# A change to a kernel

A Trainium2 kernel in Tile. Each change is traced through the code before it is run; then its result is given, and at the end why.

## The inputs

From the reference program:

~~~python
D_MODEL = 2048
BATCH = 1
SEQ = 256
DEPTH = 2
D_MIX = D_MODEL
GLA_HEADS = 4
GLA_DV = D_MIX // 2 // GLA_HEADS
GLA_DK = GLA_DV // 2
GLA_GATE_RANK = 16
GLA_TAU = 16.0
GLA_CHUNK = 64
RET_HEADS = 4
RET_DV = D_MIX // 2 // RET_HEADS
RET_DK = RET_DV
RET_CHUNK = 64
ROPE_BASE = 10000.0
D_FF = 4 * D_MODEL
EPS = 1e-6
MAX_POS_OFFSET = 1024
GLA_QK = GLA_HEADS * GLA_DK
GLA_V = GLA_HEADS * GLA_DV
RET_QK = RET_HEADS * RET_DK
RET_V = RET_HEADS * RET_DV
D_IN_PROJ = 2 * GLA_QK + 2 * GLA_V + GLA_GATE_RANK + 2 * RET_QK + 2 * RET_V
kernel_name = "hybrid_gla_retention_sqrelu"
_drawn_inputs = setup_inputs
def setup_inputs(seed: int = 0) -> dict:
    key = jax.random.key(seed)
    ks = jax.random.split(key, 16)
    f32 = jnp.float32
    x = jax.random.normal(ks[0], (BATCH, SEQ, D_MODEL), f32)
    offsets = jax.random.randint(ks[1], (BATCH, 1), 0, MAX_POS_OFFSET, dtype=jnp.int32)
    positions = offsets + jnp.arange(SEQ, dtype=jnp.int32)[None, :]
    def gain(k, n):
        return 1.0 + 0.02 * jax.random.normal(k, (DEPTH, n), f32)
    return {
        "x": x,
        "positions": positions,
        "attn_norm": gain(ks[2], D_MODEL),
        "w_in": jax.random.normal(ks[3], (DEPTH, D_MODEL, D_IN_PROJ), f32) * D_MODEL ** -0.5,
        "gla_gate_up": jax.random.normal(ks[4], (DEPTH, GLA_GATE_RANK, GLA_QK), f32) * GLA_GATE_RANK ** -0.5,
        "gla_gate_bias": 0.1 * jax.random.normal(ks[5], (DEPTH, GLA_QK), f32),
        "gla_out_norm": gain(ks[6], GLA_V),
        "ret_norm_gain": gain(ks[7], RET_V),
        "ret_norm_bias": 0.02 * jax.random.normal(ks[8], (DEPTH, RET_V), f32),
        "w_out": jax.random.normal(ks[9], (DEPTH, D_MIX, D_MODEL), f32) * D_MIX ** -0.5,
        "mlp_norm": gain(ks[10], D_MODEL),
        "w_up": jax.random.normal(ks[11], (DEPTH, D_MODEL, D_FF), f32) * D_MODEL ** -0.5,
        "w_down": jax.random.normal(ks[12], (DEPTH, D_FF, D_MODEL), f32) * D_FF ** -0.5,
        "final_norm": 1.0 + 0.02 * jax.random.normal(ks[13], (D_MODEL,), f32),
    }
def setup_inputs(seed=0):
    import zlib
    import numpy as np
    out = dict(_drawn_inputs(seed))
    spreads = {}
    factors = {'gla_out_norm': 16.832,
     'ret_norm_gain': 17.141,
     'ret_norm_bias': 17.105,
     'final_norm': 21.565,
     'mlp_norm': 4.134}
    for name, (base, spread) in spreads.items():
        noise = np.random.default_rng([zlib.crc32(name.encode()), seed]).standard_normal(out[name].shape)
        drawn = base * np.exp(spread * noise) if base else spread * noise
        out[name] = __import__('jax').numpy.asarray(drawn.astype(out[name].dtype))
    for name, factor in factors.items():
        out[name] = (out[name] * factor).astype(out[name].dtype)
    return out
~~~

## The kernel

This version passes the check below.

~~~python
from contextlib import ExitStack
import numpy as np
import concourse.bass as bass
import concourse.tile as tile
from concourse import mybir
from concourse._compat import with_exitstack
F32 = mybir.dt.float32
F32R = mybir.dt.float32r
I32 = mybir.dt.int32
AF = mybir.ActivationFunctionType
ALU = mybir.AluOpType
PSUM = bass.MemoryType.PSUM
P = 128
D = 2048
S = 256
DEPTH = 2
KT = D // P
NT = S // P
H = 4
DV = 256
GDK = 128
RANK = 16
CH = 64
DFF = 4 * D
FB = 16
NFB = DFF // P // FB
EPS = 1e-6
VS = DV + RANK
GLA_Q, GLA_K, GLA_V, GLA_G = 0, 512, 1024, 2048
GLA_R = 3072
RET_Q, RET_K, RET_V, RET_G = 3088, 4112, 5136, 6160
def w_in_plan():
    def v(g, h):
        return [("v", g, "v", h, (GLA_V if g == "g" else RET_V) + h * DV)]
    def gate(g, h):
        o = (GLA_G if g == "g" else RET_G) + h * DV
        return [("t", g, f"g{i}", h, o + i * P) for i in range(2)]
    def gla(h):
        return [("t", "g", "k0", h, GLA_K + h * GDK), ("t", "g", "q0", h, GLA_Q + h * GDK)]
    def ret(h):
        return [("t", "r", f"{n}{i}", h, o + h * DV + i * P) for n, o in (("k", RET_K), ("q", RET_Q))
                for i in range(2)]
    plan = gate("g", 0) + gate("g", 1) + v("g", 0) + gate("g", 2) + gla(0)
    plan += v("g", 1) + gla(1) + v("g", 2) + gla(2) + gate("g", 3) + v("g", 3) + gla(3)
    for h in range(2):
        plan += gate("r", h) + v("r", h) + ret(h)
    plan += v("r", 2) + ret(2) + v("r", 3) + ret(3) + gate("r", 2) + gate("r", 3)
    return plan
NFIRST = 4
C_DM, C_TRI, C_ID, C_MSK, C_ONE, C_N = 0, 1024, 1152, 1280, 1536, 1537
N_ATT, N_MLP, N_FIN, N_GLA, N_RG, N_RB, N_INV, N_N = 0, 32, 64, 80, 96, 112, 128, 129
TWO_PI = 2.0 * np.pi
PI1 = 6.28125
PI2 = float(np.float32(np.round((TWO_PI - PI1) * 2**21) / 2**21))
PI3 = float(np.float32(TWO_PI - PI1 - PI2))
PI_F = float(np.nextafter(np.float32(np.pi), np.float32(0)))
MAGIC = 12582912.0
def constants():
    c = np.zeros((P, C_N), np.float32)
    p = np.arange(P)[:, None]
    i = np.arange(S)[None, :]
    for h in range(H):
        lg = np.float64(np.log1p(-(np.float32(2.0) ** np.float32(-5 - h)), dtype=np.float32))
        m = np.where(i >= p, np.exp(lg * np.maximum(i - p, 0)), 0.0) / 16.0
        c[:, C_DM + h * S:C_DM + (h + 1) * S] = m
    j = np.arange(P)[None, :]
    c[:, C_TRI:C_TRI + P] = np.where((p <= j) & (p // CH == j // CH), 1.0 / 16.0, 0.0)
    c[:, C_ID:C_ID + P] = np.eye(P)
    c[:, C_ONE] = 1.0
    c[:, C_MSK:C_MSK + S] = i >= p
    return c
@with_exitstack
def hybrid_kernel(ctx: ExitStack, tc: tile.TileContext, xT, positions, w_first, w_in_t, w_in_v, w_in_v0,
                  w_out, w_up, w_down, gate_up, norms, consts, out):
    nc = tc.nc
    pool = lambda name, bufs, **kw: ctx.enter_context(tc.tile_pool(name=name, bufs=bufs, **kw))
    cp = pool("const", 1)
    rawp = pool("raw", 3)
    hip = pool("hi", 4)
    lop = pool("lo", 4)
    zp = pool("z", 33)
    tp = pool("tmp", 12)
    hp = pool("head", 14)
    mp = pool("mix", 2)
    sp = pool("small", 4)
    accp = pool("acc", 4, space=PSUM)
    mxp = pool("mx", 4, space=PSUM)
    V, A, G, T = nc.vector, nc.scalar, nc.gpsimd, nc.tensor
    x = cp.tile([P, KT, S], F32, name="x")
    cst = cp.tile([P, C_N], F32, name="cst")
    nrm = cp.tile([P, N_N], F32, name="nrm")
    nc.scalar.dma_start(out=nrm, in_=norms)
    pos = tp.tile([P, S], F32, tag="t", name="pos").bitcast(I32)
    nc.scalar.dma_start(out=pos, in_=positions.broadcast_to([P, S]))
    wup = cp.tile([RANK + 1, DEPTH, H * GDK], F32, name="wup")
    dm = lambda h: cst[:, C_DM + h * S:C_DM + (h + 1) * S]
    tri = cst[:, C_TRI:C_TRI + P]
    ident = cst[:, C_ID:C_ID + P]
    ones = cst[:, C_ONE:C_ONE + 1]
    msk = cst[:, C_MSK:C_MSK + S].bitcast(I32)
    def tmp(name):
        return tp.tile([P, S], F32, tag="t", name=name)
    def head(name, n=S):
        return hp.tile([P, S], F32, tag="h", name=name)[:, :n]
    def tt(out, a, b, op, e=None):
        return (e or V).tensor_tensor(out=out, in0=a, in1=b, op=op)
    def stt(out, a, s, b, op0, op1):
        return V.scalar_tensor_tensor(out=out, in0=a, scalar=s, in1=b, op0=op0, op1=op1)
    cos = cp.tile([P, S], F32, name="cos")
    sin = cp.tile([P, S], F32, name="sin")
    def rotary_angles():
        ang = tmp("ang")
        rnd = tmp("rnd")
        V.tensor_copy(out=ang, in_=pos)
        V.tensor_scalar(out=ang, in0=ang, scalar1=nrm[:, N_INV:N_INV + 1], scalar2=None, op0=ALU.mult)
        V.tensor_scalar(out=rnd, in0=ang, scalar1=1.0 / TWO_PI, scalar2=MAGIC, op0=ALU.mult, op1=ALU.add)
        V.tensor_scalar(out=rnd, in0=rnd, scalar1=MAGIC, scalar2=None, op0=ALU.subtract)
        for c in (PI1, PI2, PI3):
            stt(ang, rnd, -c, ang, ALU.mult, ALU.add)
        V.tensor_scalar(out=ang, in0=ang, scalar1=PI_F, scalar2=-PI_F, op0=ALU.min, op1=ALU.max)
        return ang
    def rotary_tables(ang):
        half_pi = cp.tile([P, 1], F32, name="half_pi")
        V.memset(half_pi, float(np.pi / 2))
        mag = tmp("mag")
        A.activation(out=mag, in_=ang, func=AF.Abs)
        A.activation(out=sin, in_=ang, func=AF.Sin)
        A.activation(out=cos, in_=mag, func=AF.Sin, bias=half_pi[:, 0:1], scale=-1.0)
        nc.scalar.preload_act_table_set("natural_log_exp_and_others")
    def load(src, n):
        raw = rawp.tile([P, 8 * VS], F32, tag="raw", name="raw")
        nc.sync.dma_start(out=raw[:, :n], in_=src)
        return raw[:, :n]
    def split(raw):
        n = raw.shape[1]
        hi = hip.tile([P, 4 * VS], F32R, tag="hi", name="hi")
        lo = lop.tile([P, 4 * VS], F32R, tag="lo", name="lo")
        A.copy(out=hi[:, :n], in_=raw)
        tt(lo[:, :n], raw, hi[:, :n].bitcast(F32), ALU.subtract)
        return hi, lo
    def mat(src, zs):
        acc = accp.tile([P, 512], F32, tag="acc", name="acc")
        raw = load(src, 2 * 8 * P)
        for u in range(2):
            hi, lo = split(raw[:, u * 8 * P:(u + 1) * 8 * P])
            for kk in range(8):
                k = 8 * u + kk
                ks = slice(kk * P, (kk + 1) * P)
                T.matmul(acc, hi[:, ks], zs[k], start=(k == 0), stop=False)
                T.matmul(acc[:, :S], lo[:, ks], zs[k][:, :S], start=False, stop=(k == KT - 1))
        return acc
    def total(acc):
        r = tmp("right")
        A.copy(out=r, in_=acc[:, S:])
        a = tmp("sum")
        tt(a, acc[:, :S], r, ALU.add)
        return a
    def ztile():
        return zp.tile([P, 2 * S], F32R, tag="z", name="z")
    def to_z(src):
        z = ztile()
        A.copy(out=z[:, :S], in_=src)
        tt(z[:, S:], src, z[:, :S].bitcast(F32), ALU.subtract)
        return z
    def rsqrt(v, n, y):
        t = sp.tile([P, 4], F32, tag="rs_t", name="rs_t")
        V.tensor_scalar(out=t[:, :n].bitcast(I32), in0=v.bitcast(I32), scalar1=1, scalar2=None,
                        op0=ALU.logical_shift_right)
        V.tensor_scalar(out=y[:, :n].bitcast(I32), in0=t[:, :n].bitcast(I32), scalar1=-1.0,
                        scalar2=float(0x5F3759DF), op0=ALU.mult, op1=ALU.add)
        for _ in range(3):
            tt(t[:, :n], y[:, :n], y[:, :n], ALU.mult)
            stt(t[:, :n], t[:, :n], -0.5, v, ALU.mult, ALU.mult)
            stt(y[:, :n], t[:, :n], 1.5, y[:, :n], ALU.add, ALU.mult)
    class Norm:
        def __init__(self, col):
            self.col, self.acc, self.z, self.R = col, None, [], None
        def scaled(self, k):
            g = nrm[:, self.col + k:self.col + k + 1]
            z = ztile()
            A.activation(out=z[:, :S], in_=x[:, k, :], func=AF.Copy, scale=g)
            stt(z[:, S:], x[:, k, :], g, z[:, :S].bitcast(F32), ALU.mult, ALU.subtract)
            self.z.append(z)
        def square(self, k):
            sq = tmp("sq")
            A.activation(out=sq, in_=x[:, k, :], func=AF.Square)
            if self.acc is None:
                self.acc = sq
            else:
                acc = tmp("sqacc")
                tt(acc, self.acc, sq, ALU.add)
                self.acc = acc
        def add(self, k):
            if self.col is not None:
                self.scaled(k)
            self.square(k)
        def scale(self):
            ps = mxp.tile([P, 512], F32, tag="mx", name="ps_r")
            n = self.acc.shape[1] // S
            for t in range(NT):
                for i in range(n):
                    c = i * S + t * P
                    T.matmul(ps[:, t:t + 1], self.acc[:, c:c + P], ones, start=(i == 0), stop=(i == n - 1))
            v = sp.tile([P, NT], F32, tag="rv", name="rv")
            V.tensor_scalar(out=v, in0=ps[:, :NT], scalar1=1.0 / D, scalar2=EPS, op0=ALU.mult, op1=ALU.add)
            r = cp.tile([P, NT], F32, tag="r_tok", name="r_tok", bufs=2)
            rsqrt(v, NT, r)
            self.r = r
        def spread(self):
            ps = mxp.tile([P, 512], F32, tag="mx", name="ps_R")
            for t in range(NT):
                T.matmul(ps[:, t * P:(t + 1) * P], self.r[:, t:t + 1].broadcast_to([P, P]), ident,
                         start=True, stop=True)
            R = cp.tile([P, S], F32, tag="R", name="R", bufs=2)
            A.copy(out=R, in_=ps[:, :S])
            self.R = R
    pending, now = [], [0]
    def after(n, fn, *args):
        pending.append((now[0] + n, fn, args))
    def step():
        now[0] += 1
        for p in [p for p in pending if p[0] <= now[0]]:
            pending.remove(p)
            p[1](*p[2])
    def add_squares(acc, sq):
        G.tensor_tensor(out=acc, in0=acc, in1=sq, op=ALU.add)
    s_sb = [(cp.tile([P, S], F32, name=f"s0_{i}"), cp.tile([P, P], F32, name=f"s1_{i}")) for i in range(2)]
    for a, b in s_sb:
        G.memset(a, 0.0)
        G.memset(b, 0.0)
    def load_x(a, b):
        nc.sync.dma_start(out=x[:, a:b, :], in_=xT[:, a:b, :])
    norm = Norm(N_ATT)
    first = [accp.tile([P, 512], F32, tag="acc", name="acc") for _ in range(NFIRST)]
    sqs = mp.tile([P, 4 * S], F32, tag="sqs", name="sqs", bufs=1)
    norm.acc = sqs
    load_x(0, 2)
    raws = [load(w_first[0], 8 * P)]
    load_x(2, 4)
    for i in range(8):
        if i + 1 < 8:
            raws.append(load(w_first[i + 1], 8 * P))
        if i % 2 == 1 and i < 7:
            load_x(2 * i + 2, 2 * i + 6)
        if i == 3:
            nc.scalar.dma_start(out=cst, in_=consts)
            nc.scalar.dma_start(out=wup, in_=gate_up)
        for k in (2 * i, 2 * i + 1):
            norm.scaled(k)
        hi, lo = split(raws[i])
        for kk in range(2):
            k = 2 * i + kk
            for m in range(NFIRST):
                ks = slice((kk * NFIRST + m) * P, (kk * NFIRST + m + 1) * P)
                T.matmul(first[m], hi[:, ks], norm.z[k], start=(k == 0), stop=False)
                T.matmul(first[m][:, :S], lo[:, ks], norm.z[k][:, :S], start=False, stop=(k == KT - 1))
        if i % 2 == 1:
            q = i // 2
            sq = sqs if q == 0 else mp.tile([P, 4 * S], F32, tag="sq4", name="sq4", bufs=1)
            A.activation(out=sq.rearrange("p (k s) -> p k s", k=4), in_=x[:, 4 * q:4 * q + 4, :], func=AF.Square)
            if q:
                add_squares(sqs, sq)
        if i == 1:
            ang = rotary_angles()
    rotary_tables(ang)
    ti = 0
    for l in range(DEPTH):
        z_att = norm.z
        mix = [None] * KT
        st = {}
        now[0] = 0
        cosR = mp.tile([P, S], F32, tag="cosR", name="cosR", bufs=1)
        sinR = mp.tile([P, S], F32, tag="sinR", name="sinR", bufs=1)
        late = []
        def with_R(fn, *args):
            if norm.R is None:
                late.append((fn, args))
            else:
                fn(*args)
        def spread():
            norm.spread()
            tt(cosR, cos, norm.R, ALU.mult)
            tt(sinR, sin, norm.R, ALU.mult)
            for fn, args in late:
                fn(*args)
        def values(g, h):
            n = VS if (g, h) == ("g", 0) else DV
            ps = [mxp.tile([P, 512], F32, tag="mx", name=f"ps_v{t}") for t in range(NT)]
            for half in range(2):
                if n == VS:
                    src = w_in_v0[l, half]
                else:
                    src = w_in_v[l, (h - 1) if g == "g" else (H - 1 + h), half]
                raw = load(src, 8 * n)
                for u in range(2):
                    hi, lo = split(raw[:, u * 4 * n:(u + 1) * 4 * n])
                    for kk in range(4):
                        k = 8 * half + 4 * u + kk
                        ks = slice(kk * n, (kk + 1) * n)
                        for t in range(NT):
                            zh = z_att[k][:, t * P:(t + 1) * P]
                            zl = z_att[k][:, S + t * P:S + (t + 1) * P]
                            T.matmul(ps[t][:, :n], zh, hi[:, ks], start=(k == 0), stop=False)
                            T.matmul(ps[t][:, :n], zh, lo[:, ks], start=False, stop=False)
                            T.matmul(ps[t][:, :n], zl, hi[:, ks], start=False, stop=(k == KT - 1))
                if half == 0:
                    step()
            if n == VS:
                gr = sp.tile([P, NT, RANK], F32, tag="gr", name="gr", bufs=1)
                for t in range(NT):
                    A.activation(out=gr[:, t, :], in_=ps[t][:, DV:VS], func=AF.Copy, scale=norm.r[:, t:t + 1])
                after(1, gates_t, gr)
            v = mp.tile([P, NT, DV], F32, tag="v", name="v", bufs=2)
            for t in range(NT):
                A.activation(out=v[:, t, :], in_=ps[t][:, :DV], func=AF.Copy, scale=norm.r[:, t:t + 1])
            st[g, h]["v"] = v
        def gates_t(gr):
            grT = head("grT")[:RANK + 1, :]
            V.memset(grT, 1.0)
            pt = mxp.tile([P, 512], F32, tag="mx", name="ps_gr")
            for t in range(NT):
                T.transpose(pt[:RANK, t * P:(t + 1) * P], gr[:, t, :], ident)
            V.tensor_copy(out=grT[:RANK, :], in_=pt[:RANK, :S])
            after(1, gates, grT)
        def gates(grT):
            la = []
            for t in range(NT):
                pz = mxp.tile([P, 512], F32, tag="mx", name="ps_z")
                T.matmul(pz, grT[:, t * P:(t + 1) * P], wup[:, l, :], start=True, stop=True)
                a = mp.tile([P, 512], F32, tag="la", name="la", bufs=2)
                for i in range(2):
                    cs = slice(i * S, (i + 1) * S)
                    e = tmp("ge")
                    A.activation(out=e, in_=pz[:, cs], func=AF.Abs)
                    A.activation(out=e, in_=e, func=AF.Exp, scale=-1.0)
                    A.activation(out=e, in_=e, func=AF.Ln, bias=1.0)
                    stt(a[:, cs], pz[:, cs], 0.0, e, ALU.min, ALU.subtract)
                la.append(a)
            st["la"] = la
        def silu_gate(g, h, a):
            gt = tmp("g")
            tt(gt, a, norm.R, ALU.mult)
            e = tmp("ge")
            A.activation(out=e, in_=gt, func=AF.Exp, scale=-1.0)
            V.tensor_scalar(out=e, in0=e, scalar1=1.0, scalar2=None, op0=ALU.add)
            V.reciprocal(out=e, in_=e)
            sg = head("sg")
            tt(sg, gt, e, ALU.mult)
            st[g, h]["sg"].append(sg)
        def gla_decay(h):
            pb = mxp.tile([P, 512], F32, tag="mx", name="ps_b")
            for t in range(NT):
                T.matmul(pb[:, t * P:(t + 1) * P], st["la"][t][:, h * GDK:(h + 1) * GDK], tri, start=True, stop=True)
            bl = sp.tile([P, 4], F32, tag="bl", name="bl")
            V.tensor_copy(out=bl, in_=pb[:, CH - 1:S:CH])
            eb = head("eb")
            enb = head("enb")
            et = head("et", 3 * CH)
            A.activation(out=eb, in_=pb[:, :S], func=AF.Exp)
            A.activation(out=enb, in_=pb[:, :S], func=AF.Exp, scale=-1.0)
            for c in range(3):
                A.activation(out=et[:, c * CH:(c + 1) * CH], in_=pb[:, c * CH:(c + 1) * CH], func=AF.Exp,
                             scale=-1.0, bias=bl[:, c:c + 1])
            st["g", h].update(eb=eb, enb=enb, et=et)
        def gla_k(h, a):
            d = st["g", h]
            kr = tmp("kr")
            tt(kr, a, norm.R, ALU.mult)
            d["kd"] = head("kd")
            d["kt"] = head("kt", 3 * CH)
            tt(d["kd"], kr, d["enb"], ALU.mult)
            tt(d["kt"], kr[:, :3 * CH], d["et"], ALU.mult)
        def gla_q(h, a):
            d = st["g", h]
            eb = d["eb"]
            qr = tmp("qr")
            tt(qr, a, norm.R, ALU.mult)
            qd = head("qd")
            stt(qd, qr, GDK ** -0.5, eb, ALU.mult, ALU.mult)
            qx = head("qx", 3 * CH)
            d1 = eb[:, 2 * CH - 1:2 * CH]
            d2 = eb[:, 3 * CH - 1:3 * CH]
            V.tensor_scalar(out=qx[:, :CH], in0=qd[:, 2 * CH:3 * CH], scalar1=d1, scalar2=None, op0=ALU.mult)
            V.tensor_scalar(out=qx[:, 2 * CH:], in0=qd[:, 3 * CH:], scalar1=d2, scalar2=None, op0=ALU.mult)
            V.tensor_scalar(out=qx[:, CH:2 * CH], in0=qx[:, 2 * CH:], scalar1=d1, scalar2=None, op0=ALU.mult)
            d.update(qd=qd, qx=qx)
        def gla_scores(h):
            d = st["g", h]
            kd, kt, qd, qx = d["kd"], d["kt"], d["qd"], d["qx"]
            ps = mxp.tile([P, 512], F32, tag="mx", name="ps_s")
            def mm(rows, cols, k, q):
                T.matmul(ps[rows, cols], k, q, start=True, stop=True)
            up, dn, c = slice(0, CH), slice(CH, P), lambda a, b: slice(a * CH, b * CH)
            mm(slice(0, P), c(0, 2), kd[:, :P], qd[:, :P])
            mm(up, c(1, 2), kt[:, c(0, 1)], qd[:, c(1, 2)])
            mm(up, c(2, 4), kt[:, c(0, 1)], qx[:, c(0, 2)])
            mm(dn, c(2, 3), kt[:, c(1, 2)], qd[:, c(2, 3)])
            mm(dn, c(3, 4), kt[:, c(1, 2)], qx[:, c(2, 3)])
            mm(slice(0, P), c(4, 6), kd[:, P:], qd[:, P:])
            mm(up, c(5, 6), kt[:, c(2, 3)], qd[:, c(3, 4)])
            s0, s1 = s_sb[h % 2]
            V.copy_predicated(out=s0, mask=msk, data=ps[:, :S])
            V.copy_predicated(out=s1, mask=msk[:, :P], data=ps[:, S:S + P])
            d["s"] = (s0, s1)
        def rotate(a, b):
            u, w = tmp("u"), tmp("w")
            o = [head("rot0"), head("rot1")]
            tt(o[0], a, cosR, ALU.mult)
            tt(u, b, sinR, ALU.mult)
            tt(o[0], o[0], u, ALU.subtract)
            tt(o[1], b, cosR, ALU.mult)
            tt(w, a, sinR, ALU.mult)
            tt(o[1], o[1], w, ALU.add)
            return o
        def ret_scores(h):
            d = st["r", h]
            k, q = d["k"], d["q"]
            ps = mxp.tile([P, 512], F32, tag="mx", name="ps_s")
            for i in range(2):
                T.matmul(ps[:, :S], k[i][:, :P], q[i], start=(i == 0), stop=(i == 1))
            for i in range(2):
                T.matmul(ps[:, S:S + P], k[i][:, P:], q[i][:, P:], start=(i == 0), stop=(i == 1))
            s0, s1 = head("s0"), head("s1", P)
            tt(s0, ps[:, :S], dm(h), ALU.mult)
            tt(s1, ps[:, S:S + P], dm(h)[:, :P], ALU.mult)
            d["s"] = (s0, s1)
        def head_out(g, h):
            d = st[g, h]
            (s0, s1), v = d["s"], d["v"]
            po = mxp.tile([P, NT, DV], F32, tag="mx", name="ps_o")
            T.matmul(po[:, 0, :], s0[:, :P], v[:, 0, :], start=True, stop=True)
            T.matmul(po[:, 1, :], s0[:, P:], v[:, 0, :], start=True, stop=False)
            T.matmul(po[:, 1, :], s1, v[:, 1, :], start=False, stop=True)
            mv = sp.tile([P, NT, 2], F32, tag="mv", name="mv")
            for t in range(NT):
                bs = sp.tile([P, 6], F32, tag="bs", name="bs")
                V.bn_stats(out=bs, in_=po[:, t, :])
                V.bn_aggr(out=mv[:, t, :], in_=bs)
            ms = sp.tile([P, NT], F32, tag="ms", name="ms")
            if g == "g":
                tt(ms, mv[:, :, 0], mv[:, :, 0], ALU.mult)
                stt(ms, ms, EPS, mv[:, :, 1], ALU.add, ALU.add)
            else:
                V.tensor_scalar(out=ms, in0=mv[:, :, 1], scalar1=EPS, scalar2=None, op0=ALU.add)
            y = sp.tile([P, NT], F32, tag="rs_y", name="rs_y")
            rsqrt(ms, NT, y)
            on = [head("on0"), head("on1")]
            for t in range(NT):
                if g == "g":
                    V.tensor_scalar(out=on[t], in0=po[:, t, :], scalar1=y[:, t:t + 1], scalar2=None, op0=ALU.mult)
                else:
                    V.tensor_scalar(out=on[t], in0=po[:, t, :], scalar1=mv[:, t, 0:1],
                                    scalar2=y[:, t:t + 1], op0=ALU.subtract, op1=ALU.mult)
            d["on"] = on
        def head_mix(g, h):
            d = st[g, h]
            pt = mxp.tile([P, 2, S], F32, tag="mx", name="ps_t")
            for i in range(2):
                for t in range(NT):
                    T.transpose(pt[:, i, t * P:(t + 1) * P], d["on"][t][:, i * P:(i + 1) * P], ident)
            for i in range(2):
                f = l * 8 + 2 * h + i
                m = tmp("m")
                col = (N_GLA if g == "g" else N_RG) + f
                stt(m, pt[:, i, :], nrm[:, col:col + 1], d["sg"][i], ALU.mult, ALU.mult)
                if g == "r":
                    m2 = tmp("m2")
                    stt(m2, d["sg"][i], nrm[:, N_RB + f:N_RB + f + 1], m, ALU.mult, ALU.add)
                    m = m2
                mix[(0 if g == "g" else 8) + 2 * h + i] = to_z(m)
        plan = w_in_plan()
        for n, (what, g, part, h, _) in enumerate(plan):
            d = st.setdefault((g, h), {"sg": []})
            if what == "v":
                values(g, h)
            else:
                if l == 0 and n < NFIRST:
                    acc = first[n]
                else:
                    acc = mat(w_in_t[ti], z_att)
                    ti += 1
                if part == "k0" and g == "g":
                    gla_decay(h)
                a = total(acc)
                if part[0] == "g":
                    with_R(silu_gate, g, h, a)
                    if g == "r" and h >= H - 2 and part == "g1":
                        after(0, head_mix, g, h)
                elif g == "g":
                    if part == "k0":
                        gla_k(h, a)
                    else:
                        gla_q(h, a)
                        after(1, gla_scores, h)
                        after(2, head_out, g, h)
                        after(4, head_mix, g, h)
                else:
                    d.setdefault("ab", []).append(a)
                    if part[1] == "1":
                        d[part[0]] = rotate(*d.pop("ab"))
                    if part == "q1":
                        after(1, ret_scores, h)
                        after(2, head_out, g, h)
                        if h < H - 2:
                            after(4, head_mix, g, h)
            n0 = NFIRST - 1 if l == 0 else 0
            if n == n0:
                norm.scale()
            if n == n0 + 1:
                spread()
            step()
        def residual(acc, m):
            tt(x[:, m, :], x[:, m, :], acc[:, :S], ALU.add)
            tt(x[:, m, :], x[:, m, :], acc[:, S:], ALU.add)
        norm = Norm(N_MLP + l * KT)
        for m in range(KT):
            acc = mat(w_out[l, m], mix)
            residual(acc, m)
            norm.add(m)
            step()
        after(1, norm.scale)
        after(2, norm.spread)
        nxt = Norm(N_ATT + (l + 1) * KT if l + 1 < DEPTH else None)
        late = []
        def up(a, us, f):
            if norm.R is None:
                late.append((a, us, f))
                return
            while late:
                up(*late.pop(0))
            g = tmp("ug")
            tt(g, a, norm.R, ALU.mult)
            u = tmp("uu")
            stt(u, g, 0.0, g, ALU.max, ALU.mult)
            us[f] = to_z(u)
        for b in range(NFB):
            us = [None] * FB
            for f in range(FB):
                acc = mat(w_up[l, b * FB + f], norm.z)
                a = total(acc)
                step()
                up(a, us, f)
            for m in range(KT):
                acc = mat(w_down[l, b, m], us)
                residual(acc, m)
                if b == NFB - 1:
                    nxt.add(m)
                step()
        norm = nxt
    norm.scale()
    norm.spread()
    for q in range(4):
        y = rawp.tile([P, 8 * VS], F32, tag="raw", name="raw")[:, :4 * S].rearrange("p (k s) -> p k s", k=4)
        for i in range(4):
            k = 4 * q + i
            stt(y[:, i, :], x[:, k, :], nrm[:, N_FIN + k:N_FIN + k + 1], norm.R, ALU.mult, ALU.mult)
        nc.sync.dma_start(out=out[:, 4 * q:4 * q + 4, :], in_=y)
def tiles_of(w):
    *lead, kp, mj = w.shape
    a = w.reshape(*lead, kp // P, P, mj // P, P)
    n = len(lead)
    a = a.transpose(*range(n), n + 2, n + 1, n, n + 3)
    return np.ascontiguousarray(a).reshape(*lead, mj // P, P, (kp // P) * P)
def strips_of(w):
    *lead, kp, n = w.shape
    a = w.reshape(*lead, 2, 8, P, n)
    m = len(lead)
    a = a.transpose(*range(m), m, m + 2, m + 1, m + 3)
    return np.ascontiguousarray(a).reshape(*lead, 2, P, 8 * n)
def first_of(w):
    a = w.reshape(KT // 2, 2, P, NFIRST * P)
    return np.ascontiguousarray(a.transpose(0, 2, 1, 3)).reshape(KT // 2, P, 2 * NFIRST * P)
def columns(a):
    return np.ascontiguousarray(a.reshape(-1, P).T)
def kernel(**inputs):
    import concourse.bacc as _bacc
    from concourse.bass_utils import run_bass_kernel_spmd as _run
    a = {k: np.asarray(v) for k, v in inputs.items()}
    w_in = a["w_in"]
    plan = w_in_plan()
    t_cols = np.concatenate([w_in[:, :, c:c + P] for what, _, _, _, c in plan if what == "t"], axis=2)
    v_cols = [c for what, _, _, _, c in plan if what == "v"]
    v0 = np.concatenate([w_in[:, :, v_cols[0]:v_cols[0] + DV], w_in[:, :, GLA_R:GLA_R + RANK]], axis=2)
    vs = np.stack([w_in[:, :, c:c + DV] for c in v_cols[1:]], axis=1)
    w_down = a["w_down"].reshape(DEPTH, NFB, FB * P, D)
    arrays = {
        "xT": np.ascontiguousarray(a["x"][0].reshape(S, KT, P).transpose(2, 1, 0)),
        "positions": np.ascontiguousarray(a["positions"]),
        "w_first": first_of(t_cols[0, :, :NFIRST * P]),
        "w_in_t": tiles_of(t_cols).reshape(-1, P, D)[NFIRST:],
        "w_in_v": strips_of(vs),
        "w_in_v0": strips_of(v0),
        "w_out": tiles_of(a["w_out"]),
        "w_up": tiles_of(a["w_up"]),
        "w_down": tiles_of(w_down),
        "gate_up": np.ascontiguousarray(
            np.concatenate([a["gla_gate_up"], a["gla_gate_bias"][:, None, :]], axis=1).transpose(1, 0, 2)),
        "norms": np.ascontiguousarray(np.concatenate(
            [columns(a[n]) for n in ("attn_norm", "mlp_norm", "final_norm", "gla_out_norm",
                                     "ret_norm_gain", "ret_norm_bias")]
            + [(10000.0 ** (-np.arange(0, DV, 2) / DV)).astype(np.float32)[:, None]], axis=1)),
        "consts": constants(),
    }
    nc = _bacc.Bacc("TRN2", target_bir_lowering=False, num_devices=1)
    args = [nc.dram_tensor(n, v.shape, mybir.dt.from_np(v.dtype), kind="ExternalInput").ap()
            for n, v in arrays.items()]
    args.append(nc.dram_tensor("y", (P, KT, S), F32, kind="ExternalOutput").ap())
    with tile.TileContext(nc) as tc:
        hybrid_kernel(tc, *args)
    r = _run(nc, [arrays], core_ids=[0])
    y = r.results[0]["y"]
    return np.ascontiguousarray(y.transpose(2, 1, 0)).reshape(1, S, D)
~~~

## The check

Each version is built for the chip and then run in the instruction-level simulator with its race detector on. The run must end, and the outputs must be finite and agree with the reference within bounds. A version can fail by a data race, a semaphore race, a deadlock, NaN or inf, wrong values, a read of memory that it has not written, or a refusal by the build. The simulator fills memory that was never written with NaN and refuses most reads of bytes that still belong to an earlier tile. Tile gives a tile its slot at its first write; tiles of one tag take their slots in the order in which the code first writes them, while other ready work may be reordered; a deadlock over slots is found when the kernel is built.

## Change 1, to the kernel above

~~~diff
--- before.py
+++ after.py
@@ -40,13 +40,17 @@
     def ret(h):
         return [("t", "r", f"{n}{i}", h, o + h * DV + i * P) for n, o in (("k", RET_K), ("q", RET_Q))
                 for i in range(2)]
-    plan = gate("g", 0) + gate("g", 1) + v("g", 0) + gate("g", 2) + gla(0)
-    plan += v("g", 1) + gla(1) + v("g", 2) + gla(2) + gate("g", 3) + v("g", 3) + gla(3)
-    for h in range(2):
-        plan += gate("r", h) + v("r", h) + ret(h)
-    plan += v("r", 2) + ret(2) + v("r", 3) + ret(3) + gate("r", 2) + gate("r", 3)
-    return plan
+    plan = []
+    for h in range(H):
+        plan += ret(h) + v("r", h) + gate("r", h)
+    for h in range(H - 2):
+        plan += gla(h) + v("g", h) + gate("g", h)
+    a, b = H - 2, H - 1
+    return plan + gla(a) + gla(b) + v("g", a) + v("g", b) + gate("g", a) + gate("g", b)
 NFIRST = 4
+SC, OU, MX = 3, 5, 7
+AHEAD = 2
+MIX_ORDER = list(range(8, 16)) + list(range(8))
 C_DM, C_TRI, C_ID, C_MSK, C_ONE, C_N = 0, 1024, 1152, 1280, 1536, 1537
 N_ATT, N_MLP, N_FIN, N_GLA, N_RG, N_RB, N_INV, N_N = 0, 32, 64, 80, 96, 112, 128, 129
 TWO_PI = 2.0 * np.pi
@@ -71,7 +75,7 @@
     return c
 @with_exitstack
 def hybrid_kernel(ctx: ExitStack, tc: tile.TileContext, xT, positions, w_first, w_in_t, w_in_v, w_in_v0,
-                  w_out, w_up, w_down, gate_up, norms, consts, out):
+                  w_out_first, w_out, w_up, w_down, gate_up, norms, consts, out):
     nc = tc.nc
     pool = lambda name, bufs, **kw: ctx.enter_context(tc.tile_pool(name=name, bufs=bufs, **kw))
     cp = pool("const", 1)
@@ -90,8 +94,8 @@
     cst = cp.tile([P, C_N], F32, name="cst")
     nrm = cp.tile([P, N_N], F32, name="nrm")
     nc.scalar.dma_start(out=nrm, in_=norms)
+    A.preload_act_table_set("trig_and_small")
     pos = tp.tile([P, S], F32, tag="t", name="pos").bitcast(I32)
-    nc.scalar.dma_start(out=pos, in_=positions.broadcast_to([P, S]))
     wup = cp.tile([RANK + 1, DEPTH, H * GDK], F32, name="wup")
     dm = lambda h: cst[:, C_DM + h * S:C_DM + (h + 1) * S]
     tri = cst[:, C_TRI:C_TRI + P]
@@ -106,31 +110,44 @@
         return (e or V).tensor_tensor(out=out, in0=a, in1=b, op=op)
     def stt(out, a, s, b, op0, op1):
         return V.scalar_tensor_tensor(out=out, in0=a, scalar=s, in1=b, op0=op0, op1=op1)
-    cos = cp.tile([P, S], F32, name="cos")
-    sin = cp.tile([P, S], F32, name="sin")
+    trig = cp.tile([P, 2, S], F32, name="trig")
+    sin, cos = trig[:, 0, :], trig[:, 1, :]
     def rotary_angles():
-        ang = tmp("ang")
         rnd = tmp("rnd")
-        V.tensor_copy(out=ang, in_=pos)
-        V.tensor_scalar(out=ang, in0=ang, scalar1=nrm[:, N_INV:N_INV + 1], scalar2=None, op0=ALU.mult)
-        V.tensor_scalar(out=rnd, in0=ang, scalar1=1.0 / TWO_PI, scalar2=MAGIC, op0=ALU.mult, op1=ALU.add)
+        V.tensor_copy(out=sin, in_=pos)
+        V.tensor_scalar(out=sin, in0=sin, scalar1=nrm[:, N_INV:N_INV + 1], scalar2=None, op0=ALU.mult)
+        V.tensor_scalar(out=rnd, in0=sin, scalar1=1.0 / TWO_PI, scalar2=MAGIC, op0=ALU.mult, op1=ALU.add)
         V.tensor_scalar(out=rnd, in0=rnd, scalar1=MAGIC, scalar2=None, op0=ALU.subtract)
         for c in (PI1, PI2, PI3):
-            stt(ang, rnd, -c, ang, ALU.mult, ALU.add)
-        V.tensor_scalar(out=ang, in0=ang, scalar1=PI_F, scalar2=-PI_F, op0=ALU.min, op1=ALU.max)
-        return ang
-    def rotary_tables(ang):
-        half_pi = cp.tile([P, 1], F32, name="half_pi")
-        V.memset(half_pi, float(np.pi / 2))
-        mag = tmp("mag")
-        A.activation(out=mag, in_=ang, func=AF.Abs)
-        A.activation(out=sin, in_=ang, func=AF.Sin)
-        A.activation(out=cos, in_=mag, func=AF.Sin, bias=half_pi[:, 0:1], scale=-1.0)
-        nc.scalar.preload_act_table_set("natural_log_exp_and_others")
-    def load(src, n):
-        raw = rawp.tile([P, 8 * VS], F32, tag="raw", name="raw")
-        nc.sync.dma_start(out=raw[:, :n], in_=src)
-        return raw[:, :n]
+            stt(sin, rnd, -c, sin, ALU.mult, ALU.add)
+        V.tensor_scalar(out=sin, in0=sin, scalar1=PI_F, scalar2=-PI_F, op0=ALU.min, op1=ALU.max)
+        stt(cos, sin, -1.0, sin, ALU.mult, ALU.max)
+        V.tensor_scalar(out=cos, in0=cos, scalar1=-1.0, scalar2=float(np.pi / 2), op0=ALU.mult, op1=ALU.add)
+    def rotary_tables():
+        A.activation(out=trig, in_=trig, func=AF.Sin)
+        tc.keep_in_program_order(A.preload_act_table_set("natural_log_exp_and_others"))
+    def w_pieces():
+        for i in range(KT // 2):
+            yield w_first[i], 1
+        ti, vi = 0, 0
+        for l in range(DEPTH):
+            for n, (what, *_) in enumerate(w_in_plan()):
+                if what == "v":
+                    for half in range(2):
+                        yield (w_in_v0[l, half] if vi == 0 else w_in_v[l, vi - 1, half]), 2
+                    vi = (vi + 1) % (2 * H)
+                elif l or n >= NFIRST:
+                    yield w_in_t[ti], 2
+                    ti += 1
+            for i in range(KT // 4):
+                yield w_out_first[l, i], 2
+            for m in range(NFIRST, KT):
+                yield w_out[l, m - NFIRST], 2
+            for b in range(NFB):
+                for f in range(FB):
+                    yield w_up[l, b * FB + f], 2
+                for m in range(KT):
+                    yield w_down[l, b, m], 2
     def split(raw):
         n = raw.shape[1]
         hi = hip.tile([P, 4 * VS], F32R, tag="hi", name="hi")
@@ -138,17 +155,49 @@
         A.copy(out=hi[:, :n], in_=raw)
         tt(lo[:, :n], raw, hi[:, :n].bitcast(F32), ALU.subtract)
         return hi, lo
-    def mat(src, zs):
-        acc = accp.tile([P, 512], F32, tag="acc", name="acc")
-        raw = load(src, 2 * 8 * P)
+    def split_pieces():
+        for src, parts in w_pieces():
+            raw = rawp.tile([P, 8 * VS], F32, tag="raw", name="raw")
+            n = src.shape[-1]
+            nc.sync.dma_start(out=raw[:, :n], in_=src)
+            for u in range(parts):
+                yield split(raw[:, u * (n // parts):(u + 1) * (n // parts)])
+    stream, ahead = split_pieces(), []
+    def take(n=AHEAD):
+        while len(ahead) <= n:
+            ahead.append(next(stream, None))
+        return ahead.pop(0)
+    def mm3(acc, hi, lo, j, z, k):
+        js = slice(j * P, (j + 1) * P)
+        T.matmul(acc, hi[:, js], z, start=(k == 0), stop=False)
+        T.matmul(acc[:, :S], lo[:, js], z[:, :S], start=False, stop=(k == KT - 1))
+    def new_acc():
+        return accp.tile([P, 512], F32, tag="acc", name="acc")
+    def mat(zs):
+        acc = new_acc()
         for u in range(2):
-            hi, lo = split(raw[:, u * 8 * P:(u + 1) * 8 * P])
+            hi, lo = take()
             for kk in range(8):
-                k = 8 * u + kk
-                ks = slice(kk * P, (kk + 1) * P)
-                T.matmul(acc, hi[:, ks], zs[k], start=(k == 0), stop=False)
-                T.matmul(acc[:, :S], lo[:, ks], zs[k][:, :S], start=False, stop=(k == KT - 1))
+                mm3(acc, hi, lo, kk, zs[8 * u + kk], 8 * u + kk)
         return acc
+    def mats(zs, order, before, done):
+        accs = [new_acc() for _ in range(NFIRST)]
+        kept = []
+        for i in range(KT // 2):
+            before(i)
+            hi, lo = take()
+            if i < 6:
+                for kk in range(2):
+                    for m in range(NFIRST):
+                        mm3(accs[m], hi, lo, kk * NFIRST + m, zs[order[2 * i + kk]], 2 * i + kk)
+            else:
+                kept.append((hi, lo))
+        for m in range(NFIRST):
+            for i, (hi, lo) in enumerate(kept):
+                for kk in range(2):
+                    k = 12 + 2 * i + kk
+                    mm3(accs[m], hi, lo, kk * NFIRST + m, zs[order[k]], k)
+            done(m, accs[m])
     def total(acc):
         r = tmp("right")
         A.copy(out=r, in_=acc[:, S:])
@@ -169,9 +218,10 @@
         V.tensor_scalar(out=y[:, :n].bitcast(I32), in0=t[:, :n].bitcast(I32), scalar1=-1.0,
                         scalar2=float(0x5F3759DF), op0=ALU.mult, op1=ALU.add)
         for _ in range(3):
-            tt(t[:, :n], y[:, :n], y[:, :n], ALU.mult)
-            stt(t[:, :n], t[:, :n], -0.5, v, ALU.mult, ALU.mult)
-            stt(y[:, :n], t[:, :n], 1.5, y[:, :n], ALU.add, ALU.mult)
+            tt(t[:, :n], y[:, :n], y[:, :n], ALU.mult, G)
+            tt(t[:, :n], t[:, :n], v, ALU.mult, G)
+            G.tensor_scalar(out=t[:, :n], in0=t[:, :n], scalar1=-0.5, scalar2=1.5, op0=ALU.mult, op1=ALU.add)
+            tt(y[:, :n], y[:, :n], t[:, :n], ALU.mult, G)
     class Norm:
         def __init__(self, col):
             self.col, self.acc, self.z, self.R = col, None, [], None
@@ -222,48 +272,41 @@
         for p in [p for p in pending if p[0] <= now[0]]:
             pending.remove(p)
             p[1](*p[2])
-    def add_squares(acc, sq):
-        G.tensor_tensor(out=acc, in0=acc, in1=sq, op=ALU.add)
     s_sb = [(cp.tile([P, S], F32, name=f"s0_{i}"), cp.tile([P, P], F32, name=f"s1_{i}")) for i in range(2)]
     for a, b in s_sb:
         G.memset(a, 0.0)
         G.memset(b, 0.0)
     def load_x(a, b):
         nc.sync.dma_start(out=x[:, a:b, :], in_=xT[:, a:b, :])
+    def load_x(a, b):
+        nc.sync.dma_start(out=x[:, a:b, :], in_=xT[:, a:b, :])
     norm = Norm(N_ATT)
-    first = [accp.tile([P, 512], F32, tag="acc", name="acc") for _ in range(NFIRST)]
-    sqs = mp.tile([P, 4 * S], F32, tag="sqs", name="sqs", bufs=1)
-    norm.acc = sqs
-    load_x(0, 2)
-    raws = [load(w_first[0], 8 * P)]
-    load_x(2, 4)
-    for i in range(8):
-        if i + 1 < 8:
-            raws.append(load(w_first[i + 1], 8 * P))
-        if i % 2 == 1 and i < 7:
+    norm.acc = mp.tile([P, 4 * S], F32, tag="sqs", name="sqs", bufs=1)
+    first = []
+    def begin(i):
+        if i == 0:
+            load_x(0, 2)
+        if i % 2 == 0 and i < 6:
             load_x(2 * i + 2, 2 * i + 6)
+        if i == 6:
+            load_x(14, 16)
+        if i == 2:
+            nc.sync.dma_start(out=pos, in_=positions.broadcast_to([P, S]))
         if i == 3:
             nc.scalar.dma_start(out=cst, in_=consts)
             nc.scalar.dma_start(out=wup, in_=gate_up)
         for k in (2 * i, 2 * i + 1):
             norm.scaled(k)
-        hi, lo = split(raws[i])
-        for kk in range(2):
-            k = 2 * i + kk
-            for m in range(NFIRST):
-                ks = slice((kk * NFIRST + m) * P, (kk * NFIRST + m + 1) * P)
-                T.matmul(first[m], hi[:, ks], norm.z[k], start=(k == 0), stop=False)
-                T.matmul(first[m][:, :S], lo[:, ks], norm.z[k][:, :S], start=False, stop=(k == KT - 1))
         if i % 2 == 1:
             q = i // 2
-            sq = sqs if q == 0 else mp.tile([P, 4 * S], F32, tag="sq4", name="sq4", bufs=1)
+            sq = norm.acc if q == 0 else mp.tile([P, 4 * S], F32, tag="sq4", name="sq4", bufs=1)
             A.activation(out=sq.rearrange("p (k s) -> p k s", k=4), in_=x[:, 4 * q:4 * q + 4, :], func=AF.Square)
             if q:
-                add_squares(sqs, sq)
-        if i == 1:
-            ang = rotary_angles()
-    rotary_tables(ang)
-    ti = 0
+                G.tensor_tensor(out=norm.acc, in0=norm.acc, in1=sq, op=ALU.add)
+        if i == 5:
+            rotary_angles()
+    mats(norm.z, range(KT), begin, lambda m, acc: first.append(total(acc)))
+    rotary_tables()
     for l in range(DEPTH):
         z_att = norm.z
         mix = [None] * KT
@@ -284,16 +327,11 @@
             for fn, args in late:
                 fn(*args)
         def values(g, h):
-            n = VS if (g, h) == ("g", 0) else DV
+            n = VS if (g, h) == ("r", 0) else DV
             ps = [mxp.tile([P, 512], F32, tag="mx", name=f"ps_v{t}") for t in range(NT)]
             for half in range(2):
-                if n == VS:
-                    src = w_in_v0[l, half]
-                else:
-                    src = w_in_v[l, (h - 1) if g == "g" else (H - 1 + h), half]
-                raw = load(src, 8 * n)
                 for u in range(2):
-                    hi, lo = split(raw[:, u * 4 * n:(u + 1) * 4 * n])
+                    hi, lo = take()
                     for kk in range(4):
                         k = 8 * half + 4 * u + kk
                         ks = slice(kk * n, (kk + 1) * n)
@@ -402,7 +440,7 @@
             V.copy_predicated(out=s0, mask=msk, data=ps[:, :S])
             V.copy_predicated(out=s1, mask=msk[:, :P], data=ps[:, S:S + P])
             d["s"] = (s0, s1)
-        def rotate(a, b):
+        def rotate(d, part, a, b):
             u, w = tmp("u"), tmp("w")
             o = [head("rot0"), head("rot1")]
             tt(o[0], a, cosR, ALU.mult)
@@ -411,7 +449,7 @@
             tt(o[1], b, cosR, ALU.mult)
             tt(w, a, sinR, ALU.mult)
             tt(o[1], o[1], w, ALU.add)
-            return o
+            d[part] = o
         def ret_scores(h):
             d = st["r", h]
             k, q = d["k"], d["q"]
@@ -426,6 +464,9 @@
             d["s"] = (s0, s1)
         def head_out(g, h):
             d = st[g, h]
+            if "v" not in d:
+                after(1, head_out, g, h)
+                return
             (s0, s1), v = d["s"], d["v"]
             po = mxp.tile([P, NT, DV], F32, tag="mx", name="ps_o")
             T.matmul(po[:, 0, :], s0[:, :P], v[:, 0, :], start=True, stop=True)
@@ -454,6 +495,9 @@
             d["on"] = on
         def head_mix(g, h):
             d = st[g, h]
+            if len(d["sg"]) < 2:
+                after(1, head_mix, g, h)
+                return
             pt = mxp.tile([P, 2, S], F32, tag="mx", name="ps_t")
             for i in range(2):
                 for t in range(NT):
@@ -474,35 +518,27 @@
             if what == "v":
                 values(g, h)
             else:
-                if l == 0 and n < NFIRST:
-                    acc = first[n]
-                else:
-                    acc = mat(w_in_t[ti], z_att)
-                    ti += 1
+                a = first[n] if l == 0 and n < NFIRST else total(mat(z_att))
                 if part == "k0" and g == "g":
                     gla_decay(h)
-                a = total(acc)
                 if part[0] == "g":
                     with_R(silu_gate, g, h, a)
-                    if g == "r" and h >= H - 2 and part == "g1":
-                        after(0, head_mix, g, h)
                 elif g == "g":
                     if part == "k0":
                         gla_k(h, a)
                     else:
                         gla_q(h, a)
-                        after(1, gla_scores, h)
-                        after(2, head_out, g, h)
-                        after(4, head_mix, g, h)
+                        after(SC, gla_scores, h)
+                        after(OU, head_out, g, h)
+                        after(MX, head_mix, g, h)
                 else:
                     d.setdefault("ab", []).append(a)
                     if part[1] == "1":
-                        d[part[0]] = rotate(*d.pop("ab"))
+                        with_R(rotate, d, part[0], *d.pop("ab"))
                     if part == "q1":
-                        after(1, ret_scores, h)
-                        after(2, head_out, g, h)
-                        if h < H - 2:
-                            after(4, head_mix, g, h)
+                        after(SC, ret_scores, h)
+                        after(OU, head_out, g, h)
+                        after(MX, head_mix, g, h)
             n0 = NFIRST - 1 if l == 0 else 0
             if n == n0:
                 norm.scale()
@@ -513,10 +549,12 @@
             tt(x[:, m, :], x[:, m, :], acc[:, :S], ALU.add)
             tt(x[:, m, :], x[:, m, :], acc[:, S:], ALU.add)
         norm = Norm(N_MLP + l * KT)
-        for m in range(KT):
-            acc = mat(w_out[l, m], mix)
+        def out_tile(m, acc):
             residual(acc, m)
             norm.add(m)
+        mats(mix, MIX_ORDER, lambda i: i % 2 or step(), out_tile)
+        for m in range(NFIRST, KT):
+            out_tile(m, mat(mix))
             step()
         after(1, norm.scale)
         after(2, norm.spread)
@@ -536,12 +574,11 @@
         for b in range(NFB):
             us = [None] * FB
             for f in range(FB):
-                acc = mat(w_up[l, b * FB + f], norm.z)
-                a = total(acc)
+                a = total(mat(norm.z))
                 step()
                 up(a, us, f)
             for m in range(KT):
-                acc = mat(w_down[l, b, m], us)
+                acc = mat(us)
                 residual(acc, m)
                 if b == NFB - 1:
                     nxt.add(m)
@@ -567,9 +604,10 @@
     m = len(lead)
     a = a.transpose(*range(m), m, m + 2, m + 1, m + 3)
     return np.ascontiguousarray(a).reshape(*lead, 2, P, 8 * n)
-def first_of(w):
-    a = w.reshape(KT // 2, 2, P, NFIRST * P)
-    return np.ascontiguousarray(a.transpose(0, 2, 1, 3)).reshape(KT // 2, P, 2 * NFIRST * P)
+def first_of(w, n):
+    *lead, kp, mj = w.shape
+    a = np.moveaxis(w.reshape(*lead, KT // n, n, P, mj), -2, -3)
+    return np.ascontiguousarray(a).reshape(*lead, KT // n, P, n * mj)
 def columns(a):
     return np.ascontiguousarray(a.reshape(-1, P).T)
 def kernel(**inputs):
@@ -582,15 +620,17 @@
     v_cols = [c for what, _, _, _, c in plan if what == "v"]
     v0 = np.concatenate([w_in[:, :, v_cols[0]:v_cols[0] + DV], w_in[:, :, GLA_R:GLA_R + RANK]], axis=2)
     vs = np.stack([w_in[:, :, c:c + DV] for c in v_cols[1:]], axis=1)
+    w_out_first = a["w_out"].reshape(DEPTH, KT, P, D)[:, MIX_ORDER, :, :NFIRST * P]
     w_down = a["w_down"].reshape(DEPTH, NFB, FB * P, D)
     arrays = {
         "xT": np.ascontiguousarray(a["x"][0].reshape(S, KT, P).transpose(2, 1, 0)),
         "positions": np.ascontiguousarray(a["positions"]),
-        "w_first": first_of(t_cols[0, :, :NFIRST * P]),
+        "w_first": first_of(t_cols[0, :, :NFIRST * P], 2),
         "w_in_t": tiles_of(t_cols).reshape(-1, P, D)[NFIRST:],
         "w_in_v": strips_of(vs),
         "w_in_v0": strips_of(v0),
-        "w_out": tiles_of(a["w_out"]),
+        "w_out_first": first_of(w_out_first.reshape(DEPTH, D, NFIRST * P), 4),
+        "w_out": tiles_of(a["w_out"][:, :, NFIRST * P:]),
         "w_up": tiles_of(a["w_up"]),
         "w_down": tiles_of(w_down),
         "gate_up": np.ascontiguousarray(
~~~

### Trace

1. Hunks in order.
- `w_in_plan`: retention heads first, GLA last; adds `SC, OU, MX = 3, 5, 7`, `AHEAD = 2`, `MIX_ORDER`.
- Signature gains `w_out_first`; an activation table preload is added; the `pos` DMA moves into `begin(2)`.
- `trig` [P,2,S] replaces `sin`/`cos`; one in-place Sin.
- `w_pieces`, `split_pieces`, `take`: one weight stream, split two pieces ahead (tags raw 3, hi 4, lo 4).
- `mat`, `mats`: `mats` holds four acc tiles and keeps the last two pieces.
- `rsqrt`: Newton steps move to GpSimd.
- Prologue: `begin`; `first` now holds `total(acc)` results (tag t, 12 slots).
- `values`: VS strip belongs to ("r",0).
- `rotate` goes through `with_R`; `head_out` and `head_mix` retry.
- w_out through `mats`, then `mat`; host layouts change.

2. Stream order against consumers. Prologue: 8 pieces of 1024, 8 takes. Plan: v gives 2×2 pieces for 4 takes; t gives 2 for 2. `vi == 0` is v("r",0), matching `n = VS`; piece width 8·272/2 = 1088 = 4·VS, the hi width. `w_out_first[l,i]` is [128, 4·512]; each half holds two k × four m, matching `kk * NFIRST + m`, rows in `MIX_ORDER`. The `None` entries at the stream's end are never popped. `w_in_t` has 2·28−4 = 52 tiles; l=0 takes 24, l=1 28. Consistent.

3. hi/lo slots. At i=7 in `mats`, live pieces are 6, 7 (kept) and 8, 9 (ahead): exactly 4. Piece 8 needs piece 4's slot, freed by matmuls traced at i=4. The next `take` writes piece 10 after the kept matmuls are traced. In general, piece p+2 reuses the slot of p−2, whose readers precede it in the trace.

4. x loads. begin(0): 0:2, 2:6; begin(2): 6:10; begin(4): 10:14; begin(6): 14:16. Square at i=1 reads 0:4, i=3 4:8, i=5 8:12, i=7 12:16; each is loaded earlier in the trace. `pos` is written at i=2, read at i=5. `cos` = π/2 − max(−a, a) before Sin, inside [−π/2, π/2].

5. Layer 0 timing; entry n runs with `now` = n plus the half steps of earlier v entries. Entries 0–3 are k0,k1,q0,q1 of r0; both rotates go to `late`. At n=3, now=3: scores at 6, out at 8, mix at 10; `norm.scale()`; step→4. n=4 values: half step→5; `gr` uses `norm.r`, already set; gates_t at 6; `spread()` runs the rotates; step→6: `ret_scores` finds k, q. gates at 7. Both gates done by now=8; mix at 10. Layer 1: scale at n=0, spread at n=1 runs the k rotate before any reader.

6. Does tag t (12) deadlock in layer 0? First writes: pos, rnd, then right/sum ×4: the four sums live until the rotates at n=4. Rotates add u,w twice: at most 8 live. Between them nothing else of tag t. Closed.

7. Head pool (14), retention head per 8 steps. Head 0 with relative now: rot 4 (k,q); s0,s1 at 6 (rot freed after scores), grT at 6 freed at 7; sg 2; on 2 at 8, s freed. Head 1 starts at now=8: k rot at entry now=9 (2), mix0 at 10 frees sg,on; q rot at 11; scores at 14 (11+3). Peak about 8.

8. GLA times. Retention takes 32 steps. g0: k0 at now=32 (eb,enb,et,kd,kt), q0 at 33 (qd,qx): scores 36, out 38, mix 40. v 34→36; gates at 36,37; →38. g1: k0 at 38, q0 at 39: scores 42, out 44, mix 46. r3's mix: q1 at 27, mix 34. At now=39 live: g0 sg2,on2; g1 kd,kt,qd,qx, eb: 9–11. `s_sb[0]` is read by out g0 at 38, before g2's scores.

9. Tail. g2 k0 at 44, q0 at 45: scores 48, out 50, mix 52. g3 k0 at 46, q0 at 47: scores 50, out 52, mix 54. v(g2) starts at 48, half step→49, end→50: out g2 has v. v(g3) 50, half→51, end→52: pending order out... mix g2 was appended before out g3; `sg` for g2 is empty, so it retries at 53; out g3 runs with v. Gates: g2 g0 at 52→53 (len 1, retry 54); g1 at 53→54: mix g3 retries 55, mix g2 runs. g3 g0 at 54→55 retry 56; g1 at 55→56 mix g3 runs. All `mix` are set before `mats`. `d["on"]` is set at 50 and 52, ahead of both mixes. Head tiles at 47: g2 kd,kt,qd,qx; g3 eb,enb,et,kd,kt,qd,qx: at most 11, g1's freed at 46.

10. v slots (bufs 2). v(g3) written near 52 needs v(g1)'s slot, released by out g1 at 44; v(g2) needs g0's, 38. Retention: v(h) written at 8h+6, out(h−2) long done. Closed by trace order.

11. mx PSUM (4). During values two tiles are live; the half step can add more. At now=8h+5 nothing pending for retention (scores 8h+6, out 8h+8, mix 8h+10); g0 half step 35, g1's 41, 49, 51: none pending, apart from nothing. `gla_decay` pb is released by its activations. No cycle.

12. z slots (33). At the end of attention: z_att 16 plus mix 16 = 32; mix g3 is last. In w_out `mats`, `norm.add` needs new z: z_att is released after the last w_in matmul, so 16 mix + 16 new = 32. In layer 1, z_att was allocated during the last w_down block with `us` 16 live and the MLP norm z freed. Within 33.

13. `mats` for w_out: `done(m)` reads acc m after its k=15 stop; each acc has its own bank; `start` only at k=0 writes all 512 columns. `norm.add(m)` runs m=0..3 then 4..15, so `z` stays indexed by k. `pending` is empty there; `after(1, scale)`, `after(2, spread)` unchanged.

14. `rsqrt` on GpSimd. Operands t, y, v, ms, r all lie in SBUF pools, legal as GpSimd has no PSUM access. The Trainium skill, "GPSIMD Engine Reference", warns that consecutive Pool instructions do not order different cores; here each op reads the partitions its own core wrote, and Tile tracks the tile dependencies. Math: y·(1.5 − 0.5·v·y²), equal to before. In `head_out`, y is [P,2], n=2.

15. Activation tables. "trig_and_small" is preloaded while Copy and Square run, then Sin. Whether that set name and `tc.keep_in_program_order` are accepted by the builder is not printed; the Trainium skill does not say, beyond the back end placing a load before any activation needing one.

16. Space. Removed half_pi; trig equals sin+cos, 2 KiB; pools keep their sizes. No growth. Raw slots: stores at the end use tag raw after the stream is exhausted.

17. `la` (bufs 2) is written at now≈7 and read through g3 at 46; the next layer's write follows those reads. `cst` is loaded at begin(3), before `ones` in `scale`.

18. Weighing. No race, unwritten read or slot cycle was found. The tightest new place is hi/lo at four live pieces in `mats`, closed by `take` splitting piece p+2 only after p−2's matmuls are traced. The remaining risk is a build refusal on the unprinted table name or `keep_in_program_order`. The forecast is a pass.

Verdict before the run: it passes the check (chance of passing: 66 in 100).

### Result

The version passed the check.

## Why change 1 passed

A near version read memory that it had not written, or went out of bounds:

~~~text
RuntimeError: Attempt to read data for sbuf tensor cosR_390 (id: 74) accessed memory that's uninitialized
~~~

From that version to this one:

~~~diff
--- before.py
+++ after.py
@@ -441,5 +441,5 @@
             V.copy_predicated(out=s1, mask=msk[:, :P], data=ps[:, S:S + P])
             d["s"] = (s0, s1)
-        def rotate(a, b):
+        def rotate(d, part, a, b):
             u, w = tmp("u"), tmp("w")
             o = [head("rot0"), head("rot1")]
@@ -450,5 +450,5 @@
             tt(w, a, sinR, ALU.mult)
             tt(o[1], o[1], w, ALU.add)
-            return o
+            d[part] = o
         def ret_scores(h):
             d = st["r", h]
@@ -535,5 +535,5 @@
                     d.setdefault("ab", []).append(a)
                     if part[1] == "1":
-                        d[part[0]] = rotate(*d.pop("ab"))
+                        with_R(rotate, d, part[0], *d.pop("ab"))
                     if part == "q1":
                         after(SC, ret_scores, h)
~~~

The new plan opens each layer with `ret(0)`, so the first rotary tiles arrive before `cosR` and `sinR` hold anything. Those two are written only in `spread()`, at `n == n0 + 1`. In layer 0, `n0 = NFIRST - 1` = 3, so the write comes at entry 4, while the k pair completes at entry 1 and the q pair at entry 3. In layer 1 `spread()` comes at entry 1, after that entry's k pair.

The near version called `d[part[0]] = rotate(*d.pop("ab"))` on the spot, so `tt(o[0], a, cosR, ALU.mult)` was traced before any write of `cosR`. Tile orders accesses as traced, so a read traced first gets no writer to wait on; the message names that tile: `cosR_390 ... uninitialized`, and the first such read in the code is the layer 0 k rotate. The original kernel had the same line, protected by a plan that began with GLA entries, retention coming long after `spread()`.

This version uses `with_R(rotate, d, part[0], *d.pop("ab"))`: while `norm.R is None` the call goes into `late`, which `spread()` runs after writing `cosR` and `sinR`. The third hunk defers the call; the first two let `rotate` store `d[part] = o` itself. `after(SC, ret_scores, h)` fires at now = 6, after `spread()`, so `d["k"]` and `d["q"]` exist. The rule comes from the code.

The trace in hindsight. Step 5 decided it: both layer 0 rotates go to `late`, and `spread()` runs them before `ret_scores` at 6. Step 6 holds: no other tile of tag t is written between the four `total` calls and the rotates, and 4 sums plus two `u`, `w` pairs are at most 8 of 12 slots. Step 2 miscounts `w_in_t`: the plan has 40 "t" entries a layer (6 for each retention head, 4 for each GLA head), so `w_in_t` has 2·40−4 = 76 tiles, 36 for layer 0 and 40 for layer 1; stream and consumers still match, since both follow `w_in_plan()`. Step 10 is one step late: a retention `v` is written at now = 8h+5, after the half step, which changes no slot argument. Step 15 rested on builder behaviour not printed; the pass settles that the build accepts "trig_and_small" and `tc.keep_in_program_order`, and that the hi/lo and z slot counts of steps 3 and 12 give no deadlock. Step 18 ranked hi/lo as tightest; the near run points to `cosR`. Chip behaviour: not run.

To carry over. When a plan is reordered so that a consumer moves to the front of a layer, find for each tile it reads (`cosR`, `sinR`, `norm.R`) the entry at which the write is traced, in every layer, and check that the consumer is deferred past it.
